# Expert weight slabs: separate loads and completion semaphores for the first three passes over the 21-slot ring, and the counts of the grouped-load semaphores

A Trainium2 kernel in raw Bass, reviewed for correctness before it was run.

## The reference

~~~python
import math
import jax, jax.numpy as jnp
from jax import lax
import numpy as np
D_MODEL = 1024
BATCH = 1
SEQ = 256
DEPTH = 2
MEM_LEN = 256
EPS = 1e-6
SB_HEADS = 8
SB_HEAD_DIM = 64
SB_WIDTH = SB_HEADS * SB_HEAD_DIM
SB_BLOCK = 128
GLA_HEADS = 4
GLA_DK = 64
GLA_DV = 128
GLA_KW = GLA_HEADS * GLA_DK
GLA_VW = GLA_HEADS * GLA_DV
GLA_GATE_RANK = 16
GLA_GATE_TAU = 16.0
GLA_CHUNK = 64
CA_HEADS = 4
CA_HEAD_DIM = 128
CA_WIDTH = CA_HEADS * CA_HEAD_DIM
N_BRANCH = 3
IN_SPLITS = (SB_WIDTH, SB_WIDTH, SB_WIDTH, GLA_KW, GLA_KW, GLA_VW, GLA_GATE_RANK, GLA_VW, CA_WIDTH, N_BRANCH * D_MODEL)
IN_WIDTH = 3 * SB_WIDTH + 2 * GLA_KW + 2 * GLA_VW + GLA_GATE_RANK + CA_WIDTH + N_BRANCH * D_MODEL
D_FF = 2816
N_EXPERTS = 8
TOP_K = 2
D_FF_EXPERT = 3584
N_DENSE = (DEPTH + 1) // 2
N_MOE = DEPTH // 2
kernel_name = 'hybrid_sb_gla_memxattn_moe_trunk'
def rms_norm(x, g):
    xf = x.astype(jnp.float32)
    y = xf * lax.rsqrt(jnp.mean(xf * xf, axis=-1, keepdims=True) + EPS)
    return (y * g.astype(jnp.float32)).astype(x.dtype)
def split_heads(t, n):
    b, s, w = t.shape
    return t.reshape(b, s, n, w // n).transpose(0, 2, 1, 3)
def merge_heads(t):
    b, h, s, d = t.shape
    return t.transpose(0, 2, 1, 3).reshape(b, s, h * d)
def stick_breaking_attention(q, k, v):
    s_len, d = q.shape[2], q.shape[3]
    scale = d ** -0.5
    outs = []
    for i in range(s_len // SB_BLOCK):
        q0 = i * SB_BLOCK
        q1 = q0 + SB_BLOCK
        qb = q[:, :, q0:q1].astype(jnp.float32)
        kb = k[:, :, :q1].astype(jnp.float32)
        z = jnp.einsum('bhtd,bhsd->bhts', qb, kb) * scale
        causal = jnp.arange(q1)[None, :] < jnp.arange(q0, q1)[:, None]
        log_beta = jax.nn.log_sigmoid(z)
        log_1m_beta = jnp.where(causal, log_beta - z, 0.0)
        tail = lax.cumsum(log_1m_beta, axis=3, reverse=True) - log_1m_beta
        w = jnp.where(causal, jnp.exp(log_beta + tail), 0.0)
        outs.append(jnp.einsum('bhts,bhsd->bhtd', w.astype(v.dtype), v[:, :, :q1]))
    return jnp.concatenate(outs, axis=2)
def gla_chunked(q, k, v, log_a):
    b_, h_, s_len, dk = q.shape
    dv = v.shape[-1]
    c = GLA_CHUNK
    n = s_len // c
    qf = q.astype(jnp.float32).reshape(b_, h_, n, c, dk) * (dk ** -0.5)
    kf = k.astype(jnp.float32).reshape(b_, h_, n, c, dk)
    vf = v.astype(jnp.float32).reshape(b_, h_, n, c, dv)
    cum = jnp.cumsum(log_a.astype(jnp.float32).reshape(b_, h_, n, c, dk), axis=3)
    cum_last = cum[:, :, :, -1:, :]
    q_dec = qf * jnp.exp(cum)
    k_inv = kf * jnp.exp(-cum)
    k_end = kf * jnp.exp(cum_last - cum)
    tri = jnp.tril(jnp.ones((c, c), dtype=bool))
    scores = jnp.where(tri, jnp.einsum('bhnid,bhnjd->bhnij', q_dec, k_inv), 0.0)
    o_intra = jnp.einsum('bhnij,bhnjv->bhniv', scores, vf)
    kv_chunk = jnp.einsum('bhnjd,bhnjv->bhndv', k_end, vf)
    decay_chunk = jnp.exp(cum_last[:, :, :, 0, :])
    def step(state, inp):
        dec, kv = inp
        return dec[..., None] * state + kv, state
    _, states = lax.scan(step, jnp.zeros((b_, h_, dk, dv), jnp.float32),
                         (jnp.moveaxis(decay_chunk, 2, 0), jnp.moveaxis(kv_chunk, 2, 0)))
    states = jnp.moveaxis(states, 0, 2)
    o_inter = jnp.einsum('bhnid,bhndv->bhniv', q_dec, states)
    return (o_intra + o_inter).reshape(b_, h_, s_len, dv).astype(v.dtype)
def memory_cross_attention(q, mk, mv):
    d = q.shape[-1]
    s = jnp.einsum('bhtd,bhmd->bhtm', q.astype(jnp.float32), mk.astype(jnp.float32)) * (d ** -0.5)
    p = jax.nn.softmax(s, axis=-1)
    return jnp.einsum('bhtm,bhmd->bhtd', p.astype(mv.dtype), mv)
def hybrid_mixer(x, mem, norm_g, w_in, sb_q_g, sb_k_g, gla_a_up, gla_a_b, gla_o_g, ca_q_g, ca_k_g,
                 mem_norm_g, w_mem_kv, w_br_sb, w_br_gla, w_br_ca, w_out):
    b_, s_len, dm = x.shape
    h = rms_norm(x, norm_g)
    proj = h @ w_in
    offsets = np.cumsum(IN_SPLITS)[:-1].tolist()
    sb_q, sb_k, sb_v, g_q, g_k, g_v, g_a, g_r, ca_q, gates = jnp.split(proj, offsets, axis=-1)
    q_a = rms_norm(split_heads(sb_q, SB_HEADS), sb_q_g)
    k_a = rms_norm(split_heads(sb_k, SB_HEADS), sb_k_g)
    o_a = merge_heads(stick_breaking_attention(q_a, k_a, split_heads(sb_v, SB_HEADS)))
    log_a = jax.nn.log_sigmoid((g_a @ gla_a_up + gla_a_b).astype(jnp.float32)) / GLA_GATE_TAU
    o_b = gla_chunked(split_heads(g_q, GLA_HEADS), split_heads(g_k, GLA_HEADS),
                      split_heads(g_v, GLA_HEADS), split_heads(log_a, GLA_HEADS))
    o_b = merge_heads(rms_norm(o_b, gla_o_g)) * jax.nn.silu(g_r)
    mkv = rms_norm(mem, mem_norm_g) @ w_mem_kv
    m_k, m_v = jnp.split(mkv, 2, axis=-1)
    q_c = rms_norm(split_heads(ca_q, CA_HEADS), ca_q_g)
    k_c = rms_norm(split_heads(m_k, CA_HEADS), ca_k_g)
    o_c = merge_heads(memory_cross_attention(q_c, k_c, split_heads(m_v, CA_HEADS)))
    g = jax.nn.sigmoid(gates.astype(jnp.float32)).astype(x.dtype).reshape(b_, s_len, N_BRANCH, dm)
    merged = g[:, :, 0] * (o_a @ w_br_sb) + g[:, :, 1] * (o_b @ w_br_gla) + g[:, :, 2] * (o_c @ w_br_ca)
    return merged @ w_out
def swiglu(h, w_gate_up, w_down):
    gt, up = jnp.split(h @ w_gate_up, 2, axis=-1)
    return (jax.nn.silu(gt) * up) @ w_down
def moe_swiglu(h, w_router, w_gate_up, w_down):
    b_, s_len, dm = h.shape
    t = h.reshape(-1, dm)
    logits = (t @ w_router).astype(jnp.float32)
    top_val, top_idx = lax.top_k(logits, TOP_K)
    top_w = jax.nn.softmax(top_val, axis=-1)
    combine = jnp.sum(jax.nn.one_hot(top_idx, N_EXPERTS, dtype=jnp.float32) * top_w[..., None], axis=1)
    combine = combine.astype(t.dtype)
    y = jnp.zeros_like(t)
    for e in range(N_EXPERTS):
        y = y + combine[:, e:e + 1] * swiglu(t, w_gate_up[e], w_down[e])
    return y.reshape(b_, s_len, dm)
def setup_inputs(seed: int = 0) -> dict:
    key = jax.random.key(seed)
    ks = jax.random.split(key, 24)
    f32 = jnp.float32
    L = DEPTH
    def nrm(k, shape, fan_in):
        return jax.random.normal(k, shape, f32) * (fan_in ** -0.5)
    def gain(k, shape):
        return 1.0 + 0.1 * jax.random.normal(k, shape, f32)
    return {
        'x': jax.random.normal(ks[0], (BATCH, SEQ, D_MODEL), f32),
        'mem': jax.random.normal(ks[1], (BATCH, MEM_LEN, D_MODEL), f32),
        'mix_norm_g': gain(ks[2], (L, D_MODEL)),
        'w_in': nrm(ks[3], (L, D_MODEL, IN_WIDTH), D_MODEL),
        'sb_q_g': gain(ks[4], (L, SB_HEAD_DIM)),
        'sb_k_g': gain(ks[5], (L, SB_HEAD_DIM)),
        'gla_a_up': nrm(ks[6], (L, GLA_GATE_RANK, GLA_KW), GLA_GATE_RANK),
        'gla_a_b': 0.1 * jax.random.normal(ks[7], (L, GLA_KW), f32),
        'gla_o_g': gain(ks[8], (L, GLA_DV)),
        'ca_q_g': gain(ks[9], (L, CA_HEAD_DIM)),
        'ca_k_g': gain(ks[10], (L, CA_HEAD_DIM)),
        'mem_norm_g': gain(ks[11], (L, D_MODEL)),
        'w_mem_kv': nrm(ks[12], (L, D_MODEL, 2 * CA_WIDTH), D_MODEL),
        'w_br_sb': nrm(ks[13], (L, SB_WIDTH, D_MODEL), SB_WIDTH),
        'w_br_gla': nrm(ks[14], (L, GLA_VW, D_MODEL), GLA_VW),
        'w_br_ca': nrm(ks[15], (L, CA_WIDTH, D_MODEL), CA_WIDTH),
        'w_out': nrm(ks[16], (L, D_MODEL, D_MODEL), D_MODEL),
        'ffn_norm_g': gain(ks[17], (L, D_MODEL)),
        'ff_w_gate_up': nrm(ks[18], (N_DENSE, D_MODEL, 2 * D_FF), D_MODEL),
        'ff_w_down': nrm(ks[19], (N_DENSE, D_FF, D_MODEL), D_FF),
        'moe_w_router': nrm(ks[20], (N_MOE, D_MODEL, N_EXPERTS), D_MODEL),
        'moe_w_gate_up': nrm(ks[21], (N_MOE, N_EXPERTS, D_MODEL, 2 * D_FF_EXPERT), D_MODEL),
        'moe_w_down': nrm(ks[22], (N_MOE, N_EXPERTS, D_FF_EXPERT, D_MODEL), D_FF_EXPERT),
    }
def reference(x, mem, mix_norm_g, w_in, sb_q_g, sb_k_g, gla_a_up, gla_a_b, gla_o_g, ca_q_g, ca_k_g,
              mem_norm_g, w_mem_kv, w_br_sb, w_br_gla, w_br_ca, w_out, ffn_norm_g,
              ff_w_gate_up, ff_w_down, moe_w_router, moe_w_gate_up, moe_w_down):
    for layer in range(DEPTH):
        x = x + hybrid_mixer(x, mem, mix_norm_g[layer], w_in[layer], sb_q_g[layer], sb_k_g[layer],
                             gla_a_up[layer], gla_a_b[layer], gla_o_g[layer], ca_q_g[layer], ca_k_g[layer],
                             mem_norm_g[layer], w_mem_kv[layer], w_br_sb[layer], w_br_gla[layer],
                             w_br_ca[layer], w_out[layer])
        h = rms_norm(x, ffn_norm_g[layer])
        j = layer // 2
        if layer % 2 == 0:
            x = x + swiglu(h, ff_w_gate_up[j], ff_w_down[j])
        else:
            x = x + moe_swiglu(h, moe_w_router[j], moe_w_gate_up[j], moe_w_down[j])
    return x
_drawn_inputs = setup_inputs
def setup_inputs(seed=0):
    import zlib
    import numpy as np
    out = dict(_drawn_inputs(seed))
    spreads = {}
    factors = {'ca_q_g': 2.844}
    for name, (base, spread) in spreads.items():
        noise = np.random.default_rng([zlib.crc32(name.encode()), seed]).standard_normal(out[name].shape)
        drawn = base * np.exp(spread * noise) if base else spread * noise
        out[name] = __import__('jax').numpy.asarray(drawn.astype(out[name].dtype))
    for name, factor in factors.items():
        out[name] = (out[name] * factor).astype(out[name].dtype)
    return out
~~~

## The kernel before

This version passed the check below.

Parts that the change does not touch are left out, as marked.

~~~python
from contextlib import ExitStack
import concourse.bass as bass
from concourse import mybir
F32 = mybir.dt.float32
F32R = mybir.dt.float32r
I32 = mybir.dt.int32
U32 = mybir.dt.uint32
ALU = mybir.AluOpType
ACT = mybir.ActivationFunctionType
AX = mybir.AxisListType
P = 128
SEQ, DM, MEM = 256, 1024, 256
NT = SEQ // P
KT = DM // P
LAYERS = 2
EPS = 1e-6
BW = 512
SB_HEADS, SB_DH = 8, 64
GLA_HEADS, GLA_DK, GLA_DV, GLA_CHUNK, GATE_RANK, GATE_TAU = 4, 64, 128, 64, 16, 16.0
CA_HEADS, CA_DH = 4, 128
BRANCHES = 3
D_FF, EXPERTS, D_EXP = 2816, 8, 3584
C_SBQ, C_SBK, C_SBV, C_GQK, C_GV = 0, BW, 2 * BW, 3 * BW, 4 * BW
C_GA = C_GV + GLA_HEADS * GLA_DV
C_GR = C_GA + GATE_RANK
C_CAQ = C_GR + GLA_HEADS * GLA_DV
C_GATE = C_CAQ + CA_HEADS * CA_DH
SLAB = 1024
RAW, SPLIT = 5, 5
AHEAD = SPLIT - 1
CA_DELAY = 4
GROUP = 4
EXP_SLAB = 2048
EXP_RAW, LOAD = 21, 3
FF_BLOCKS = [(c, min(BW, D_FF - c)) for c in range(0, D_FF, BW)]
FF_PARTS = [FF_BLOCKS[:3], FF_BLOCKS[3:]]
FF_KT = 3 * BW // P
STEP = [(c, min(DM, D_EXP - c)) for c in range(0, D_EXP, DM)]
STEPS = len(STEP)
GU = [KT * 2 * w // EXP_SLAB for _, w in STEP]
DN = [w // P * DM // EXP_SLAB for _, w in STEP]
EXP_SLABS = sum(GU) + sum(DN)
HT = DM // P
LANE, LANES = 32, 4
OUT = DM // LANES
HT_END = STEP[-1][1] // P
assert EXP_SLABS % EXP_RAW == 0 and EXP_RAW % LOAD == 0
def blocks_of(i):
    return BLOCKS_AT[i] if type(i) is int and i < len(BLOCKS_AT) else FEW_BLOCKS
def column(n):
    return slice(n, n + 1) if type(n) is int else bass.ds(n, 1)
def is_first(i):
    return type(i) is int and i == 0
WIDE_BLOCKS, FEW_BLOCKS = 3, 2
CAP, FEW = WIDE_BLOCKS * LANE, FEW_BLOCKS * LANE
BLOCKS_AT = (3, 2, 3, 2, 3, 3, 2)
FEW_SLOTS = EXPERTS - BLOCKS_AT.count(WIDE_BLOCKS)
RANK_OF_SLOT = (0, 1, 5, 2, 6, 7, 3, 4)
OVER = 6
SLOTS = EXPERTS + OVER
TURNS = 4
BIAS = 32
GAINS = 16 * LAYERS * 10
class Product:
    def __init__(self, name, layer, kind, lhs, slabs, width, banks, taker):
        self.name, self.layer, self.kind, self.lhs = name, layer, kind, lhs
        self.slabs, self.width, self.banks, self.taker = slabs, width, banks, taker
        n = len(slabs)
        if name.startswith("branch") or name == "out":
            sizes = [min(GROUP, n - i) for i in range(0, n, GROUP)]
        elif name == "ff_down":
            sizes = [GROUP] + [1] * (n - 2 * GROUP) + [GROUP]
        else:
            sizes = [1] * n
        self.set_groups(sizes, {i for i, k in enumerate(sizes) if k > 1})
    def set_groups(self, sizes, by_tile):
        self.groups = [range(sum(sizes[:i]), sum(sizes[:i + 1])) for i in range(len(sizes))]
        self.by_tile = by_tile
def product_table(w_in, w_mem_kv, w_br, w_out, ff_gu, ff_down):
    table = []
# ... lines 81 to 90 left out
    def cols(name, layer, w, c, width, lhs, taker, pair=None):
        if pair is None:
            pair = turn[0] % 2
            turn[0] += 1
# ... lines 95 to 125 left out
def trunk(nc, x_in, mem_in, mix_norm_g, w_in, sb_q_g, sb_k_g, gla_a_up, gla_a_b, gla_o_g, ca_q_g,
          ca_k_g, mem_norm_g, w_mem_kv, w_br_sb, w_br_gla, w_br_ca, w_out, ffn_norm_g, ff_gate_up,
          ff_down, moe_router, moe_slabs, out):
    table = product_table(w_in, w_mem_kv, (w_br_sb, w_br_gla, w_br_ca), w_out, ff_gate_up[0],
                          ff_down[0])
    flat = [s for p in table for s in p.slabs]
    PRE = len(flat)
# ... lines 133 to 135 left out
    with ExitStack() as ctx:
        def sb(name, shape, dt=F32):
            return ctx.enter_context(nc.sbuf_tensor(name, shape, dt))
        def sem(name):
            return ctx.enter_context(nc.semaphore(name))
# ... lines 141 to 154 left out
        token_no = sb("token_no", [P, NT, 2])
        slot_i = sb("slot_i", [1, 1 + EXPERTS + OVER], I32)
        topu = sb("topu", [P, NT, EXPERTS], U32)
        token_of = sb("token_of", [P, 1], I32)
        route_w = sb("route_w", [P, KT, EXPERTS])
        with ExitStack() as trunk_only:
            def early(name, shape, dt=F32):
                return trunk_only.enter_context(nc.sbuf_tensor(name, shape, dt))
# ... lines 163 to 183 left out
            a_up = early("a_up", [BIAS + 1, LAYERS, GLA_HEADS * GLA_DK])
        exp_raw = sb("exp_raw", [P, EXP_RAW, EXP_SLAB])
        with nc.sbuf_tensor("xg_tok", [P, DM], F32) as xg_tok:
            pass
# ... lines 188 to 193 left out
        small = sb("small", [P, 1536])
        exp_slots = [exp_raw[:, n, :] for n in range(EXP_RAW)]
        route_x = exp_raw[:, 19, :].rearrange("p (t k c) -> p t k c", t=NT, k=KT)
        xt1 = r1[:, 0:4096].rearrange("p (s k t) -> p s k t", s=2, k=KT)
# ... lines 198 to 229 left out
        E = EXPERTS
# ... lines 231 to 245 left out
        pa = ctx.enter_context(nc.psum_tensor("pa", [P, 4 * BW], F32))
        ps = ctx.enter_context(nc.psum_tensor("ps", [P, 4 * BW], F32))
        raw_ready = [sem(f"raw_ready{i}") for i in range(RAW)]
        hi_ready, lo_ready, slab_used = sem("hi_ready"), sem("lo_ready"), sem("slab_used")
        taken = {"act": sem("act_took"), "dve": sem("dve_took"), "rows": sem("tile_took")}
        tile_done, left_done = sem("tile_done"), sem("left_done")
        side_ready, side_free = sem("side_ready"), sem("side_free")
        first_tile = [sem("mem_tile0_loaded"), sem("mem_tile1_loaded")]
        mem_reloaded, first_gain = sem("mem_reloaded"), sem("first_gain")
        x_loaded, gain_loaded, gains_loaded = (sem(n) for n in (
            "x_loaded", "gain_loaded", "gains_loaded"))
        consts = sem("consts")
        norm_sq, norm_ms, norm_rs, norm_done = (sem(f"norm_{n}") for n in ("sq", "ms", "rs", "done"))
        turn_ready, turn_hi, turn_lo = sem("turn_ready"), sem("turn_hi"), sem("turn_lo")
        head_ms, head_rs, head_scaled, head_done = (sem(f"head_{n}") for n in (
            "ms", "rs", "scaled", "done"))
        sb_sp, sb_uu, sb_um, sb_min, sb_exp, sb_wm, sb_hi, sb_tri, sb_u_hi, sb_u_lo = (
            sem(f"sb_{n}") for n in ("softplus", "u", "u_masked", "arg", "weight", "weight_masked",
                                     "hi", "tri", "u_hi", "u_lo"))
        gla_lg, gla_la, gla_exp, gla_dec, gla_sc, gla_zero, gla_mask, gla_state, \
            gla_o, gla_scaled, gla_hi = (sem(f"gla_{n}") for n in (
                "lg", "la", "exp", "dec", "scores", "zero", "masked", "states", "o",
                "scaled", "hi"))
        ca_max, ca_exp, ca_scaled, ca_pt, ca_ptv, ca_hi = (sem(f"ca_{n}") for n in (
            "max", "exp", "scaled", "pT_act", "pT_dve", "hi"))
        branch_lo = sem("branch_lo")
        merge_step = sem("merge_step")
        ff_h, ff_hi, ff_lo = (sem(f"ff_{n}") for n in ("h", "hi", "lo"))
        act_step, dve_step, pool_step = sem("act_step"), sem("dve_step"), sem("pool_step")
        r_const, r_assign, r_gap, r_wd, r_table = (sem(f"route_{n}") for n in (
            "consts", "assigned", "gap", "weights", "table"))
        route_loaded, route_h, route_turned, route_act, route_dve, route_logit, route_pos, \
            route_count = (sem(f"route_{n}") for n in (
                "w_loaded", "h", "turned", "x_act", "x_dve", "logits", "positions", "counts"))
        h_stored = sem("h_stored")
        sel_ready, token_found, token_ready, token_seen, token_loaded = (sem(n) for n in (
            "sel_ready", "token_found", "token_ready", "token_seen", "token_loaded"))
        gathered, x_act, x_dve, selt_turned, selt_ready = (sem(n) for n in (
            "gathered", "x_act", "x_dve", "selt_turned", "selt_ready"))
        e_silu, e_h, e_turned, e_act, e_dve, y_ready, scattered, added = (sem(n) for n in (
            "e_silu", "e_h", "e_turned", "e_act", "e_dve", "y_ready", "scattered", "added"))
        stored, tail_scattered = sem("stored"), sem("tail_scattered")
        first_ready = [sem(f"first_ready{i}") for i in range(EXP_RAW)]
        more_ready = [sem(f"more_ready{i}") for i in range(EXP_RAW // LOAD)]
        end_ready = [sem(f"end_ready{i}") for i in range(LOAD)]
        END = EXP_SLABS - LOAD
        def load_ready(i, j):
            if j % EXP_RAW == END % EXP_RAW:
                return i * 16
            return i * (16 * EXP_SLABS // EXP_RAW) + 16 * (j // EXP_RAW)
        def wait_slab(pe, i, j):
            if is_first(i) and j < EXP_RAW:
                pe.wait_ge(first_ready[j], 16)
            elif j >= END:
                pe.wait_ge(end_ready[j - END], i * 16 + 16)
            elif j % LOAD == 0:
                pe.wait_ge(more_ready[j % EXP_RAW // LOAD], load_ready(i, j))
        def lanes_wide(s):
            return STEP[s][1] // LANES
        def hidden_tiles(s):
            return lanes_wide(s) // P
        def turned_hidden(s):
            dst = ps[:, DM:2 * DM] if s < STEPS - 1 else pa[:, 3 * BW:4 * BW]
            return dst.rearrange("p (m c) -> p m c", c=P)
        def gate_up(s, h, blocks):
            w = lanes_wide(s)
            return pa[:, 0:blocks * BW].rearrange("p (b c) -> p b c", c=BW)[:, :, h * w:(h + 1) * w]
        def hidden_rows(s, blocks):
            w = lanes_wide(s)
            return hs[:, 0:blocks * w].rearrange("p (b c) -> p b c", c=w)
        def dve_number(i, s):
            wide = sum(b == WIDE_BLOCKS for b in BLOCKS_AT[:i])
            return wide * (STEPS - 1) + s + 1
        def lane(a, g):
            return a[g * LANE:(g + 1) * LANE]
        def raw_slot(j):
            return w_raw[:, j % RAW, :]
        def by_rows(a):
            return a.rearrange("p (k c) -> p k c", k=KT)
        def stacked(s):
            return w_hi[:, s % SPLIT, 0:2 * KT * GATE_RANK].rearrange("p (k c) -> p k c", k=KT)
        h_rows = nc.dram_tensor("h_rows", [SEQ, DM], F32)
        sizes = []
        for p in table:
            for s in p.slabs:
                sizes.append(KT * p.width if p.width < 256 else SLAB)
        block = ctx.enter_context(nc.Block())
        def in_order(side_work, product, alone):
            waiting = []
            def side():
                while waiting:
                    try:
                        next(waiting[0][1])
                        return
                    except StopIteration:
                        waiting.pop(0)
            def finish(name=None):
                while waiting and (name is None or any(n == name for n, _ in waiting)):
                    side()
            alone["start"]()
            for p in table:
# ... lines 347 to 354 left out
                elif after_norm(p):
                    finish()
                    alone["ffn_tokens"](p.layer)
                elif p is last_down:
                    waiting.append(("memory", alone["memory"](p.layer + 1)))
                product(p, side, finish)
# ... lines 361 to 368 left out
        NORMED = ("mem_k", "sb_q", "sb_k", "ca_q")
# ... lines 370 to 399 left out
        def after_norm(p):
            return p is first_gate
        def last_out(p):
            return p.name == "out" and p.layer == LAYERS - 1
        def first_out(p):
            return p.name == "out" and p.layer == 0
        LEFT, RIGHT = slice(0, BW), slice(BW, DM)
        LEFT_K, RIGHT_K = slice(0, KT // 2), slice(KT // 2, KT)
# ... lines 408 to 417 left out
        def head_number(p):
            return [q for q in table if q.name in NORMED].index(p) + 1
        def head_dim(p):
            return SB_DH if p.name in ("sb_q", "sb_k") else CA_DH
        def hidden_before(p):
            return sum(len(FF_PARTS[i]) for i in range([q for q in table if q.name == "ff_down"]
                                                       .index(p)))
        def hidden_tile(p):
            c = [q for q in table if q.name == "ff_up"].index(p)
            part = [x for x in FF_PARTS if FF_BLOCKS[c] in x][0]
            return (FF_BLOCKS[c][0] - part[0][0]) // P
        @block.sync
        def _(sp):
            sp.dma_start(hn[:, 0, :], memory_in[:, 0, :]).then_inc(first_tile[0], 16)
            sp.dma_start(gain[:, :], mem_norm_g[0].rearrange("(o d) -> o d", o=1)
                         .broadcast_to([P, DM])).then_inc(first_gain, 16)
            sp.dma_start(hn[:, 1, :], memory_in[:, 1, :]).then_inc(first_tile[1], 16)
            EARLY = {20: 1, 16: 1, 15: 1, 13: 1, 12: 1, 10: 1, 4: 1, 3: 1, 2: 1, 1: 2}
            branch1 = [p for p in table if p.name == "branch1"][-1]
            last_gate = [p for p in table if p.name == "gate1"][-1]
            def first_slabs():
                for j in (0, 1, 2, 3, 4, 20, 5, 6, 7, 17, 18, 9, 10, 11, 12, 13, 14, 15, 8, 16, 19):
                    if j == 0:
                        sp.wait_ge(branch_lo, BRANCHES + 1)
                    elif j == 1:
                        sp.wait_ge(branch_lo, BRANCHES + 2)
                    elif j == 4:
                        sp.wait_ge(ca_max, LAYERS)
                    elif j == 20:
                        sp.wait_ge(slab_used, branch1.end)
                    elif j == 5:
                        sp.wait_ge(branch_lo, BRANCHES + 3)
                    elif j == 17:
                        sp.wait_ge(slab_used, last_gate.end)
                    elif j == 9:
                        sp.wait_ge(lo_ready, PRE)
                    elif j == 11:
                        sp.wait_ge(slab_used, PRE)
                    elif j == 8:
                        sp.wait_ge(norm_done, NT * 3 * LAYERS)
                    elif j == 19:
                        sp.wait_ge(route_logit, NT)
                    sp.dma_start(exp_slots[j], moe_slabs[0, j // LOAD, :, j % LOAD, :])\
                        .then_inc(first_ready[j], 16)
                    yield
            def expert_slabs(e, i):
                for j in range(EXP_RAW if is_first(i) else 0, END, LOAD):
                    sp.wait_ge(slab_used, i * EXP_SLABS + (PRE + j + LOAD - EXP_RAW))
                    n = j % EXP_RAW
                    sp.dma_start(exp_raw[:, n:n + LOAD, :].rearrange("p a n -> p (a n)"),
                                 moe_slabs[bass.ds(e, 1), j // LOAD]
                                 .rearrange("e p a n -> (e p) (a n)"))\
                        .then_inc(more_ready[n // LOAD], 16)
                for j in range(END, EXP_SLABS):
                    sp.wait_ge(slab_used, i * EXP_SLABS + (PRE + j + 1 - EXP_RAW))
                    sp.dma_start(exp_slots[j % EXP_RAW], moe_slabs[bass.ds(e, 1), j // LOAD, :, j % LOAD, :]
                                 .rearrange("e p n -> (e p) n"))\
                        .then_inc(end_ready[j - END], 16)
            first = first_slabs()
            for s, src in enumerate(flat):
                if s == 2:
                    sp.dma_start(xs[:, :, :], tokens).then_inc(x_loaded, 16)
                if s == 8 * RAW:
                    sp.dma_start(route_w[:, :, :], moe_router[0].rearrange("(k p) n -> p k n", p=P))\
                        .then_inc(route_loaded, 16)
                if s >= RAW:
                    sp.wait_ge(lo_ready, s - RAW + 1)
                dst = raw_slot(s)[:, 0:sizes[s]]
                if len(src.shape) == 3:
                    dst = dst.rearrange("p (k n) -> p k n", k=src.shape[1])
                sp.dma_start(dst, src).then_inc(raw_ready[s % RAW], 16)
                for _ in range(EARLY.get(PRE - s, 0)):
                    next(first)
            for _ in first:
                pass
            expert_slabs(0, 0)
            sp.wait_ge(r_table, 1)
            slots = sp.value_load(slot_i[0:1, 0:1], min_val=EXPERTS, max_val=SLOTS)
            with sp.Fori(1, slots) as i:
                e = sp.value_load(slot_i[0:1, bass.ds(i + 1, 1)], min_val=0, max_val=EXPERTS - 1)
                expert_slabs(e, i)
            for t in range(NT):
                sp.wait_ge(added, slots * NT + (t + 1))
                sp.dma_start(result[:, t, :], xs[:, t, :]).then_inc(stored, 16)
            sp.wait_ge(stored, NT * 16)
        @block.gpsimd
        def _(pool):
            steps = 0
            def link(ins):
                nonlocal steps
                steps += 1
                ins.then_inc(pool_step, 1)
                pool.wait_ge(pool_step, steps)
            gain_order = [g[l] for l in range(LAYERS) for g in (mem_norm_g, mix_norm_g, ffn_norm_g)]
            def load_gain(k):
                pool.wait_ge(norm_done, NT * k)
                pool.dma_start(gain[:, :], gain_order[k].rearrange("(o d) -> o d", o=1)
                               .broadcast_to([P, DM])).then_inc(gain_loaded, 16)
            def start():
                link(pool.memset(half[:, :], -0.5))
                link(pool.memset(ident[:, :], 0.0))
                pool.affine_select(out=ident[:, :], in_=ident[:, :], compare_op=ALU.not_equal,
                                   fill=1.0, base=0, pattern=[[-1, P]], channel_multiplier=1)\
                    .then_inc(consts, 1)
                pool.wait_ge(consts, 1)
                load_gain(1)
                inverse_root(mem_rstd)
            def mixer_constants():
                link(pool.memset(a_up[:, :, :], 0.0))
                for l in range(LAYERS):
                    for i, (g, n) in enumerate(((sb_q_g, SB_DH), (sb_k_g, SB_DH), (gla_o_g, GLA_DV),
                                                (ca_q_g, CA_DH), (ca_k_g, CA_DH))):
                        for r in range(0, P, n):
                            pool.dma_start(head_gains[r:r + n, l, i:i + 1],
                                           g[l].rearrange("(d o) -> d o", o=1),
                                           allow_slow_non_contiguous=True).then_inc(gains_loaded, 16)
                    for r in (0, GATE_RANK):
                        pool.dma_start(a_up[r:r + GATE_RANK, l, :], gla_a_up[l])\
                            .then_inc(gains_loaded, 16)
                    pool.dma_start(a_up[BIAS:BIAS + 1, l, :], gla_a_b[l]
                                   .rearrange("(o d) -> o d", o=1)).then_inc(gains_loaded, 16)
                link(pool.memset(gaT[:, :], 0.0))
                link(pool.memset(gaT[BIAS:BIAS + 1, :], 1.0))
                link(pool.memset(neg_tri[:, :], -1.0))
# ... lines 542 to 683 left out
            def fetch_tokens(i):
                pool.wait_ge(token_ready, i + 1)
                pool.sem_inc(token_seen, 1)
                pool.indirect_dma_start(
                    out=xg_tok[:, :], out_offset=None, in_=h_rows[:, :],
                    in_offset=bass.IndirectOffsetOnAxis(ap=token_of[:, 0:1], axis=0),
                    bounds_check=SEQ - 1, oob_is_err=False).then_inc(token_loaded, 16)
            fetch_tokens(0)
            pool.wait_ge(r_table, 1)
            slots = pool.value_load(slot_i[0:1, 0:1], min_val=EXPERTS, max_val=SLOTS)
            with pool.Fori(1, slots) as i:
                fetch_tokens(i)
        @block.scalar
        def _(act):
# ... lines 698 to 703 left out
            def split(s):
                act.wait_ge(raw_ready[s % RAW], 16 * (s // RAW + 1))
                if s >= SPLIT:
                    act.wait_ge(slab_used, s - SPLIT + 1)
                n = sizes[s]
                dst, raw = w_hi[:, s % SPLIT, 0:n], raw_slot(s)[:, 0:n]
# ... lines 710 to 713 left out
            def splits_until(n):
                nonlocal done
                while done < min(n, PRE):
                    split(done)
                    done += 1
# ... lines 719 to 773 left out
            def edge(p, at):
                if (p.name, at) == ("branch2", "tile1"):
                    turned(xt0, ps, 0)
                elif (p.name, at) == ("out", "first") or (p is first_gate and at == "first"):
                    turned(xt0, ps, 1)
                elif (p.name, at) == ("out", "tile0"):
# ... lines 780 to 792 left out
            def product(p, side, finish):
# ... lines 794 to 797 left out
                if p.taker != "act":
                    return
                act.wait_ge(slab_used, p.end)
                l = p.layer
                first_memory = l == 0 and p.name in ("mem_k", "mem_v")
# ... lines 803 to 978 left out
            def output(n, blocks):
                act.wait_ge(slab_used, n * EXP_SLABS + PRE)
                act.activation(yf[:, 0:blocks * OUT], ps[:, 0:blocks * OUT], ACT.Copy)\
                    .then_inc(y_ready, 1)
            def expert(i, blocks, blocks_ago, blocks_next):
                used = i * EXP_SLABS + PRE
                def hidden(s):
                    act.wait_ge(e_turned, i * STEPS + (s + 1))
                    m = hidden_tiles(s) * blocks if s == STEPS - 1 else min(4, 2 * blocks)
                    act.activation(hf[:, s % 2, 0:m, :], turned_hidden(s)[:, 0:m, :], ACT.Copy)\
                        .then_inc(e_act, 1)
                if not is_first(i):
                    output(i, blocks_ago)
                for s in range(STEPS):
# ... lines 993 to 1000 left out
                    used += GU[s]
                    act.wait_ge(slab_used, used)
                    act.activation(hidden_rows(s, blocks), gate_up(s, 0, blocks), ACT.Silu)\
                        .then_inc(e_silu, 1)
# ... lines 1005 to 1008 left out
            act.wait_ge(r_table, 1)
            slots = act.value_load(slot_i[0:1, 0:1], min_val=EXPERTS, max_val=SLOTS)
            for i in range(1, len(BLOCKS_AT)):
                expert(i, blocks_of(i), blocks_of(i - 1), blocks_of(i + 1))
            with act.Fori(len(BLOCKS_AT), slots) as i:
                expert(i, FEW_BLOCKS, FEW_BLOCKS, FEW_BLOCKS)
            output(slots, FEW_BLOCKS)
        @block.vector
        def _(dve):
# ... lines 1018 to 1024 left out
            def splits_until(n):
                nonlocal done
                while done < min(n, PRE):
                    s, w = done, sizes[done]
                    dve.wait_ge(hi_ready, s + 1)
# ... lines 1030 to 1057 left out
            def turned(dst, banks, t):
# ... lines 1059 to 1061 left out
                dve.tensor_tensor(
# ... lines 1063 to 1065 left out
                    .then_inc(turn_lo, 1)
                if banks is ps and t == NT - 1:
                    dve.wait_ge(turn_lo, turns)
                    dve.sem_inc(side_free, 1)
            def start():
                nonlocal norms
# ... lines 1072 to 1108 left out
            def ffn_norm(l):
                nonlocal norms
                mean_square(1)
                dve.wait_ge(route_h, 2 * NT)
                dve.sem_inc(norm_done, NT)
                norms += NT
            def route_gain(l, t, half):
# ... lines 1116 to 1128 left out
            def edge(p, at):
                if (p.name, at) == ("branch2", "tile1"):
                    turned(xt0, ps, 0)
                elif (p.name, at) == ("out", "first") or (p is first_gate and at == "first"):
                    turned(xt0, ps, 1)
                elif (p.name, at) == ("out", "tile0"):
# ... lines 1135 to 1140 left out
            def take(p, t):
# ... lines 1142 to 1145 left out
                elif not last_out(p):
                    dve.wait_ge(slab_used, p.end)
                count = NT * (p.nth - 1) + t + 1
                if last_out(p) and t == NT - 1:
# ... lines 1150 to 1154 left out
                    route_scale(0, 1)
                    dve.wait_ge(slab_used, p.end)
                    dve.tensor_tensor(xs[:, t, RIGHT], pa[:, t * DM + BW:(t + 1) * DM],
                                      xs[:, t, RIGHT], ALU.add).then_inc(taken["rows"], 1)
# ... lines 1159 to 1170 left out
                if p.name in ("out", "ff_down"):
# ... lines 1172 to 1174 left out
                    return
                b = int(p.name[-1])
                dve.wait_ge(taken["act"], acts_before(p))
                dst = hn if b == 0 else gates
# ... lines 1179 to 1181 left out
                if b == 0:
                    dve.sem_inc(merge_step, 1)
                else:
                    dve.tensor_tensor(hn[:, t, :], hn[:, t, :], gates[:, t, :], ALU.add)\
                        .then_inc(merge_step, 1)
                    dve.wait_ge(merge_step, NT * (BRANCHES * p.layer + b) + t + 1)
            def product(p, side, finish):
# ... lines 1189 to 1193 left out
                if p.taker != "dve":
                    return
                dve.wait_ge(slab_used, p.end)
                if p.name == "ff_up":
                    b = min(p.banks)
                    dve.wait_ge(taken["act"], acts_before(p))
                    dve.wait_ge(norm_rs, NT * 3)
                    for t in range(NT):
# ... lines 1202 to 1208 left out
                        else:
                            link(ins)
                    dve.sem_inc(ff_h, 1)
            heads = 0
            def mean_squares(n, dh, ms):
# ... lines 1214 to 1222 left out
            def head_work(p):
# ... lines 1224 to 1238 left out
                for t in range(NT):
# ... lines 1240 to 1246 left out
                    else:
                        link(ins)
                dve.sem_inc(side_free, 1)
                yield
            def sb_work(l):
                for c in range(SB_HEADS // 2):
# ... lines 1253 to 1258 left out
                    dve.wait_ge(sb_uu, k + 1)
                    dve.sem_inc(side_free, 1)
                    yield
                    dve.wait_ge(sb_u_hi, k + 1)
# ... lines 1263 to 1268 left out
                    dve.wait_ge(sb_min, k + 1)
                    dve.sem_inc(side_free, 1)
                    yield
                    yield
                    visit()
                    dve.wait_ge(sb_hi, k + 1)
                    link(dve.tensor_tensor(ot[0][:, 1, c, :], ps[:, 0:SEQ],
                                           ot[0][:, 0, c, :].bitcast(F32), ALU.subtract))
                    dve.sem_inc(side_free, 1)
                    yield
                dve.sem_inc(branch_lo, 1)
            def gla_work(l):
                visit()
# ... lines 1282 to 1285 left out
                dve.wait_ge(gla_la, l + 1)
                dve.sem_inc(side_free, 1)
                yield
                yield
                visit()
                dve.wait_ge(gla_exp, l + 1)
                dve.sem_inc(side_free, 1)
                link(dve.tensor_tensor(kend, gqk[:, :, 256:512], erev, ALU.mult))
                yield
                visit()
                for t in range(NT):
# ... lines 1297 to 1300 left out
                    link(dve.tensor_tensor(kiT[:, :, cols], v[:, 1], einvT[:, :, cols], ALU.mult))
                dve.sem_inc(gla_dec, 1)
                dve.sem_inc(side_free, 1)
                yield
                yield
                visit()
                for c in range(3):
# ... lines 1308 to 1313 left out
                    for b in range(2):
                        link(dve.scalar_tensor_tensor(
                            out=state[:, c, b, :], in0=state[:, c - 1, b, :],
                            scalar=ecT[:, b, last:last + 1], in1=kv[:, b, :], op0=ALU.mult,
                            op1=ALU.add))
                dve.sem_inc(gla_state, 1)
                dve.wait_ge(gla_sc, l + 1)
                dve.sem_inc(side_free, 1)
                yield
                yield
                visit()
                dve.wait_ge(gla_o, l + 1)
                dve.sem_inc(side_free, 1)
                mean_squares(GLA_HEADS, GLA_DV, ms)
                k = heads
# ... lines 1329 to 1339 left out
                for t in range(NT):
                    cols = slice(t * P, (t + 1) * P)
                    dve.wait_ge(gla_hi, NT * l + t + 1)
                    link(dve.scalar_tensor_tensor(
# ... lines 1344 to 1346 left out
                        op0=ALU.mult, op1=ALU.subtract))
                dve.sem_inc(side_free, 1)
                dve.sem_inc(branch_lo, 1)
                yield
            def ca_work(l):
# ... lines 1352 to 1360 left out
                dve.wait_ge(ca_exp, l + 1)
                dve.sem_inc(side_free, 1)
                link(dve.reciprocal(rstd[:, 0:n], rstd[:, 0:n]))
                yield
# ... lines 1365 to 1372 left out
                dve.wait_ge(ca_ptv, l + 1)
                dve.sem_inc(side_free, 1)
                yield
                yield
                visit()
                dve.wait_ge(ca_hi, l + 1)
                link(dve.tensor_tensor(ot[0][:, 1, :, :].rearrange("p h t -> p (h t)"),
                                       ps[:, 0:2 * BW],
                                       ot[0][:, 0, :, :].rearrange("p h t -> p (h t)").bitcast(F32),
                                       ALU.subtract))
                dve.sem_inc(side_free, 1)
                dve.sem_inc(branch_lo, 1)
                yield
# ... lines 1386 to 1446 left out
            def slot_tables():
# ... lines 1448 to 1480 left out
                link(dve.tensor_reduce(slotf[:, 1:1 + SLOTS], mtmp, AX.X, ALU.add))
                dve.tensor_copy(slot_i[0:1, :], slotf[0:1, :]).then_inc(r_table, 1)
                dve.wait_ge(r_wd, 1)
                link(dve.tensor_scalar(w1, wd, 1.0, None, ALU.add))
# ... lines 1485 to 1524 left out
            def expert(i, blocks, blocks_next):
# ... lines 1526 to 1530 left out
                for s in range(STEPS):
# ... lines 1532 to 1539 left out
                    used += GU[s]
                    dve.wait_ge(slab_used, used)
                    dve.wait_ge(e_silu, i * STEPS + (s + 1))
                    dve.tensor_tensor(hidden_rows(s, blocks), gate_up(s, 1, blocks),
# ... lines 1544 to 1564 left out
        def _(pe):
# ... lines 1566 to 1646 left out
            def product(p, side, finish):
                if p.name.startswith("branch"):
                    pe.wait_ge(branch_lo, BRANCHES * p.layer + int(p.name[-1]) + 1)
                lhs = lhs_of[p.lhs]
                b = min(p.banks)
# ... lines 1652 to 1694 left out
                def multiply_halves(group, t):
                    for c in range(2):
                        for i, n in enumerate(group):
# ... lines 1698 to 1703 left out
                            if c == 1:
                                ins.then_inc(slab_used, 1)
                            if (c, i) == (1, 1):
                                route_turn(1, (0, KT // 2), 2 * NT + 3)
# ... lines 1708 to 1710 left out
                for g, group in enumerate(p.groups):
                    if g not in p.by_tile:
                        if g == 0:
                            ready(range(NT))
                        multiply(group[0], range(NT)).then_inc(slab_used, 1)
                        side()
                        continue
                    for t in range(NT):
# ... lines 1719 to 1725 left out
                        for i, n in enumerate(group):
                            ins = multiply(n, [t])
                            last = n == group[-1]
                            if t == NT - 1:
                                ins.then_inc(slab_used, 1)
                            elif last and p.kind == "rows" and g == len(p.groups) - 1:
                                ins.then_inc(tile_done, 1)
# ... lines 1733 to 1990 left out
            def expert(i, blocks, blocks_ago):
                j = 0
                def gate_and_up(s, part):
# ... lines 1994 to 1996 left out
                    for q in part:
                        wait_slab(pe, i, j)
                        for kk in range(n):
# ... lines 2000 to 2002 left out
                            for b in range(blocks):
                                for g in range(LANES):
                                    c = kk * LANES * w + g * w
                                    ins = mm(lane(pa, g)[:, b * BW:b * BW + w],
                                             xf[:, k, b * LANE:(b + 1) * LANE],
                                             exp_slots[j % EXP_RAW][:, c:c + w],
                                             k == 0, k == KT - 1)
                        ins.then_inc(slab_used, 1)
                        j += 1
                def turn_hidden(s):
# ... lines 2013 to 2021 left out
                def down(s, part):
# ... lines 2023 to 2026 left out
                    for q in part:
                        wait_slab(pe, i, j)
                        for kk in range(n):
                            k = q * n + kk
                            h, a = k // tiles, k % tiles
                            for b in range(blocks):
                                for g in range(LANES):
                                    c = kk * DM + g * OUT
                                    ins = mm(lane(ps, g)[:, b * OUT:(b + 1) * OUT],
# ... lines 2036 to 2038 left out
                                             s == STEPS - 1 and k == HT_END - 1)
                        ins.then_inc(slab_used, 1)
                        j += 1
                pe.wait_ge(x_act, i + 1)
# ... lines 2043 to 2073 left out
            with pe.Fori(len(BLOCKS_AT), slots) as i:
                expert(i, FEW_BLOCKS, FEW_BLOCKS)
            pe.wait_ge(x_act, slots + 1)
            pe.wait_ge(x_dve, slots + 1)
            pe.wait_ge(selt_ready, slots)
            pe.wait_ge(y_ready, slots)
            for t, bank in enumerate((ps, pa)):
                scatter(slots, t, FEW_BLOCKS, bank, 0).then_inc(tail_scattered, 1)
_INS = ["x", "mem", "mix_norm_g", "w_in", "sb_q_g", "sb_k_g", "gla_a_up", "gla_a_b", "gla_o_g",
        "ca_q_g", "ca_k_g", "mem_norm_g", "w_mem_kv", "w_br_sb", "w_br_gla", "w_br_ca", "w_out",
# ... lines 2084 to 2109 left out
def kernel(**inputs):
# ... lines 2111 to 2115 left out
    for name in _INS + ["moe_slabs"]:
# ... lines 2117 to 2122 left out
        args.append(nc.dram_tensor(f"in_{name}", a.shape, mybir.dt.from_np(a.dtype),
                                   kind="ExternalInput").ap())
    out = nc.dram_tensor("out", [1, SEQ, DM], F32, kind="ExternalOutput").ap()
# ... lines 2126 to 2128 left out
~~~

## The change

The expert weights stream through a ring of 21 slots. After the first fill they used to arrive mostly three slabs per DMA, so a load had to wait until three slots were free and the tensor engine had to wait until three slabs had landed. The change loads the first 63 slabs (all of slot 0's expert and the first half of slot 1's) one at a time on `first_ready`, so early refills start and finish sooner. Later slabs keep the grouped loads, and the semaphores of those loads are advanced once so that the formulas in `load_ready` and `wait_slab` stay valid.

~~~diff
--- before.py
+++ after.py
@@ -31,8 +31,9 @@
 CA_DELAY = 4
 GROUP = 4
 EXP_SLAB = 2048
 EXP_RAW, LOAD = 21, 3
+SINGLE = 3 * EXP_RAW
 FF_BLOCKS = [(c, min(BW, D_FF - c)) for c in range(0, D_FF, BW)]
 FF_PARTS = [FF_BLOCKS[:3], FF_BLOCKS[3:]]
 FF_KT = 3 * BW // P
 STEP = [(c, min(DM, D_EXP - c)) for c in range(0, D_EXP, DM)]
@@ -293,10 +294,10 @@
             if j % EXP_RAW == END % EXP_RAW:
                 return i * 16
             return i * (16 * EXP_SLABS // EXP_RAW) + 16 * (j // EXP_RAW)
         def wait_slab(pe, i, j):
-            if is_first(i) and j < EXP_RAW:
-                pe.wait_ge(first_ready[j], 16)
+            if type(i) is int and i * EXP_SLABS + j < SINGLE:
+                pe.wait_ge(first_ready[j % EXP_RAW], 16 * ((i * EXP_SLABS + j) // EXP_RAW + 1))
             elif j >= END:
                 pe.wait_ge(end_ready[j - END], i * 16 + 16)
             elif j % LOAD == 0:
                 pe.wait_ge(more_ready[j % EXP_RAW // LOAD], load_ready(i, j))
@@ -459,10 +460,16 @@
                         sp.wait_ge(route_logit, NT)
                     sp.dma_start(exp_slots[j], moe_slabs[0, j // LOAD, :, j % LOAD, :])\
                         .then_inc(first_ready[j], 16)
                     yield
-            def expert_slabs(e, i):
-                for j in range(EXP_RAW if is_first(i) else 0, END, LOAD):
+            def single_slabs(e, i, js):
+                for j in js:
+                    sp.wait_ge(slab_used, i * EXP_SLABS + (PRE + j + 1 - EXP_RAW))
+                    sp.dma_start(exp_slots[j % EXP_RAW], moe_slabs[bass.ds(e, 1), j // LOAD, :, j % LOAD, :]
+                                 .rearrange("e p n -> (e p) n"))\
+                        .then_inc(first_ready[j % EXP_RAW], 16)
+            def expert_slabs(e, i, begin=0):
+                for j in range(begin, END, LOAD):
                     sp.wait_ge(slab_used, i * EXP_SLABS + (PRE + j + LOAD - EXP_RAW))
                     n = j % EXP_RAW
                     sp.dma_start(exp_raw[:, n:n + LOAD, :].rearrange("p a n -> p (a n)"),
                                  moe_slabs[bass.ds(e, 1), j // LOAD]
@@ -489,12 +496,19 @@
                 for _ in range(EARLY.get(PRE - s, 0)):
                     next(first)
             for _ in first:
                 pass
-            expert_slabs(0, 0)
+            for n in range(EXP_RAW // LOAD):
+                sp.sem_inc(more_ready[n], load_ready(1, n * LOAD) if n * LOAD < END % EXP_RAW else 16)
+            for n in range(LOAD):
+                sp.sem_inc(end_ready[n], 16)
+            single_slabs(0, 0, range(EXP_RAW, EXP_SLABS))
             sp.wait_ge(r_table, 1)
             slots = sp.value_load(slot_i[0:1, 0:1], min_val=EXPERTS, max_val=SLOTS)
-            with sp.Fori(1, slots) as i:
+            e = sp.value_load(slot_i[0:1, 2:3], min_val=0, max_val=EXPERTS - 1)
+            single_slabs(e, 1, range(EXP_RAW))
+            expert_slabs(e, 1, EXP_RAW)
+            with sp.Fori(2, slots) as i:
                 e = sp.value_load(slot_i[0:1, bass.ds(i + 1, 1)], min_val=0, max_val=EXPERTS - 1)
                 expert_slabs(e, i)
             for t in range(NT):
                 sp.wait_ge(added, slots * NT + (t + 1))
~~~

## The check

The check is the build for the chip, then a run in the instruction-level simulator with its race detector on. The run must end, and the outputs must be finite and agree with the reference within bounds. The ways it can end:

A. it passes
B. a data race: two accesses to the same memory (SBUF, PSUM or DRAM) that nothing orders, a PSUM bank conflict among them
C. a semaphore race: a wait that different increments can meet, or an increment or clear that is not ordered with a wait and can change what the wait sees
D. deadlock or hang: instructions wait on each other for ever, whether the build finds the cycle, the simulator stops, or the run times out
E. NaN or inf turns up in an output or on the way
F. wrong values: finite, but they differ from the reference by more than the check allows
G. a read of memory that was never written or still holds another tile's data, or an access out of bounds
H. the build refuses the kernel: no space, an operand or instruction that the hardware rules do not allow, or a check of the builder such as low-precision accumulation
I. the chip stops the program with an error

## The review, before the run

**Constants.** `GU` is 8+8+8+4 = 28 and `DN` is 4+4+4+2 = 14, so `EXP_SLABS` is 42. `END` is 39, `END % EXP_RAW` is 18 and `SINGLE` is 63. The single region is therefore i=0 with j 0..41, and i=1 with j 0..20. The producer issues exactly that: `first_slabs`, `single_slabs(0, 0, range(EXP_RAW, EXP_SLABS))` and `single_slabs(e, 1, range(EXP_RAW))`.

**`first_ready`.** Each semaphore receives 16 three times. PE waits for `16 * ((i * EXP_SLABS + j) // EXP_RAW + 1)`, which is 16 for slabs 0..20, 32 for 21..41 and 48 for 42..62. Each refill is issued only after the old slab is used, and PE has by then passed the previous wait. Two DMAs are never in flight on one of these semaphores, so no partial counts can mix.

**Slot reuse by singles.** The wait is `slab_used >= i*42 + PRE + j + 1 - 21`.
- For i=0, j=21 this is PRE+1, and slot 0's first slab is done.
- For i=1, j=0 this is PRE+22, and global slab 21, the previous occupant of slot 0, is done.

The increment sits on the last matmul of each slab, so the overwrite is ordered after the read. Trunk buffers lying under the ring matter only for the first fill, whose gates are unchanged.

**Move to grouped loads.** `expert_slabs(e, 1, EXP_RAW)` starts at j=21 and waits for PRE+45, so global slabs 42..44 in slots 0..2 are used. PE had waited on all three `first_ready` counts first, so the write after the single DMAs is ordered as well.

**`more_ready[0..5]`.** `sem_inc` adds `load_ready(1, 3n)` = 32. The DMA for i=1, second half, brings 48, and PE waits `load_ready(1, 21)` = 32+16 = 48. For i=2, j=0 the count and the wait are both 64. That DMA waits for PRE+66, after PE passed the 48.

**`more_ready[6]`.** It is advanced by 16. Its first DMA is i=2, j=18, giving 32, and `load_ready(2, 18)` is 32. For i=1, j=18 PE uses `first_ready[18]` instead.

**`end_ready`.** It is advanced by 16, and the i=1 DMA makes 32; PE waits `1*16+16` = 32. PE no longer waits on it at i=0.

**Least trusted place.** `sp.sem_inc` now shares semaphores with DMA completions. The Trainium skill's DMA page advises a dedicated semaphore that is 0 at its first DMA use, and these start at 16 or 32. The arithmetic still allows only one meaning: each increment precedes the DMA in SP's program order, each wait needs the full sum, and the next DMA follows PE's use. Both amounts are multiples of 16. A strict tool rule would be the remaining danger, but none appears in the code.

**Type test in `wait_slab`.** PE runs i=0..6 as Python ints before `pe.Fori(len(BLOCKS_AT), slots)`, so `type(i) is int` selects i=0 and i=1 correctly. Register trips take the old branches.

**SP loop.** `Fori(2, slots)` follows an unrolled i=1, and `slots` is at least `EXPERTS` = 8. `slot_i[0:1, 2:3]` is the old `i + 1` index for i=1. It is read after `r_table`, so it is written. With `begin=0` the loop body issues the same 16 loads as before.

**Deadlock.** SP's i=0 refills need at most PRE+21, which PE reaches from the first fill alone. SP blocks on `r_table` at the same point as before. The i=1 singles need PRE+22..PRE+42, all supplied by i=0 slabs already issued.

**Shapes and build.** The single DMA reuses the expression of the end loads, with e as an int and as a register. Thirty register-addressed DMAs now stand outside the loop; register pressure is a small unknown. No new SBUF or semaphores are allocated.

**Numerics.** The same bytes reach the same slots, and the matmul order is unchanged.

Chances: A 84%, B 3%, C 5%, D 2%, E 0.5%, F 1%, G 1%, H 3%, I 0.5%.

Forecast: A.

## The result

The version passed the check. It also gave the right result on a Trainium2 chip.

## Which parts matter

Each of these was run through the same check:

- the change without its part at lines 297 to 298 (from `if is_first(i) and j < EXP_RAW:`) of the kernel before: failed with a data race ("RaceCondition: Single-core race (core 0) / READ(exp_raw) without proper synchronization with prior op WRITE(exp_raw) that updates first_ready0 to 32, but this READ only waited on first_ready0 >= 16. The prior op is SDMA packets on HWDGE queue of SP (qSPDynamicHW) engines 0,1,2,3,4,5,6,7,8,9,10,11,12,13,14,15 (#254 on engine 0). / Prior Instruction I-550 :  SP DMACopy wait:S[slab_used]>=229 out=[dt.float32@exp_raw_set:[[43008, 128], [1, 2048]]] in=[dt.float32@in_moe_slabs_set+5505024:[[6144, 128], [1, 2048]]] queue=qSPDynamicHW mode=Copy oob_is_err=True c")
- the change without its part at lines 493 to 496 (from `expert_slabs(0, 0)`) of the kernel before: failed with a data race ("RaceCondition: Single-core race (core 0) / WRITE(exp_raw) without proper synchronization with prior op WRITE(exp_raw) that updates first_ready8 to 16, but this WRITE only waited on first_ready8 >= 0. Both are SDMA packets (numbered per (queue, engine) ring, over the whole run, in the order their producers registered them): prior is packets on HWDGE queue of SP (qSPDynamicHW) engines 0,1,2,3,4,5,6,7,8,9,10,11,12,13,14,15 (#251 on engine 0); current is packets on HWDGE queue of SP (qSPDynamicHW) engines 0,1,2,3,4,5,6,7,8,9,10,11,12,13,14,15 (#256 on engine")

## Why

Loads and waits changed together, and every new threshold can be met only after the intended slab has landed.

**Consumer side.** There are 42 slabs per expert, so 63 slabs are single: i=0 with j 0..41, and i=1 with j 0..20. Each `first_ready` semaphore gets 16 three times, and PE asks for `16 * ((i * EXP_SLABS + j) // EXP_RAW + 1)`, which is 16, 32, 48.

The first run restored the old wait test and failed: "that updates first_ready0 to 32, but this READ only waited on first_ready0 >= 16". The printed prior DMA has `wait:S[slab_used]>=229` and source offset 5505024. That offset is 21 slabs of 262144 elements, so it is slab i=0, j=21. The old branch would have asked `more_ready[0]` for `load_ready(0, 21)` = 16. The new `sem_inc` of 32 satisfies that with no data behind it.

**Producer side.** A single refill waits for `i * EXP_SLABS + (PRE + j + 1 - EXP_RAW)`: PRE+1 for i=0, j=21 and PRE+22 for i=1, j=0. PE reaches those counts only after it has waited for the slot's previous load and read it. This orders both the overwrite after the read and the second write after the first.

The second run restored `expert_slabs(0, 0)` and `sp.Fori(1, slots)`. Because `begin` defaults to 0, grouped loads then start at j=0 over slots that the first fill may still be writing. The load at j=6 covers slots 6..8 and waits only for PRE-12. The tool reports a write that "only waited on first_ready8 >= 0" against the one that "updates first_ready8 to 16". That fits the j=6 load, though its printed text is cut before the instruction.

**Return to grouped loads.** The `sem_inc` lines replace the increments of skipped grouped and end loads:
- `more_ready[0..5]` get 32. The i=1 grouped load makes 48, and the first PE wait on each, at i=1 with j = 21, 24, ..., 36, is 48.
- `more_ready[6]` gets 16. Its first load, i=2, j=18, makes 32, and the wait is 32.
- `end_ready` gets 16. The i=1 load makes 32, and the wait is 32.

No PE wait can be met by `sem_inc` alone. The boundary slab, i=1, j=21, is also a multiple of `LOAD`, which is where PE waits for a group.

Without the `sem_inc` lines alone (not run), the counts give a hang. PE at i=1, j=21 would wait for 48 on a semaphore at 16. SP would be past the i=1 loads and waiting at i=2, j=0 for `slab_used` of PRE+66, while PE stood at PRE+63.

**Type test.** If PE ran i=1 as a register, the old branch at j=0 would ask `more_ready[0]` for 32, which `sem_inc` already gives, and the read would be unordered (not run). PE's unrolled calls are in lines left out. The loop start `pe.Fori(len(BLOCKS_AT), slots)` and the passing run support that i=1 is an int.

**Not settled.** Neither run isolates the `sem_inc` lines, because the second also restores the loads at j=0. Nothing shown measures whether single loads are faster.

## On a chip

The version also gave the right result on a Trainium2 chip, so correctness there rests on a reported run, though on how many runs or inputs is not shown. Mixing `sp.sem_inc` with DMA increments departs from the Trainium skill's DMA page (DMA: Bandwidth & Descriptors), which asks that a DMA's semaphore be dedicated and 0 at first use; the code keeps the counts unambiguous by finishing each use before the next DMA. Speed is not shown.

## The review in hindsight

The forecast was right. The deciding step was counting all three semaphore families across the move from single to grouped loads, in particular `more_ready[0..5]` at 32, then 48, with PE waiting for 48. The first run with a part left out bears out the review's account of `first_ready` waits; the second shows a `slab_used` wait too low to order a load after the first fill, which fits its account of slot reuse.

The place it trusted least, `sp.sem_inc`, was a reasonable choice, and it closed the doubt with order and sums. It could have put the point more sharply: no PE wait is low enough for `sem_inc` alone to meet it, which is what the first run shows going wrong with the old waits. Its remark that PE runs i=0..6 as Python ints is inferred from the loop start, since the unrolled calls are left out.

## What to carry to other kernels

When some DMAs of a ring move to another semaphore, recount every wait on both the old and the new semaphore, and change producer and consumer together; here the new loads with the old waits raced. If skipped increments are made up by hand, check that no remaining wait can be met by them without data. When a default start index replaces a special case, recheck every call site that relied on the special case. The Trainium skill's DMA page warns that DMAs in flight together on one semaphore can satisfy a wait early, so show that each slot's next load follows the last wait on its semaphore.
